# A change to a kernel

A Trainium2 kernel in raw Bass. Each change is traced through the code before it is run; then its result is given, and at the end why.

## The inputs

From the reference program:

~~~python
D_MODEL = 1024
BATCH = 1
SEQ = 256
DEPTH = 2
N_A = DEPTH // 2
N_B = DEPTH - N_A
N_DENSE = (DEPTH + 1) // 2
N_MOE = DEPTH // 2
N_MEM = 256
M_HEADS = 4
M_HEAD_DIM = 64
M_W = M_HEADS * M_HEAD_DIM
A_HEADS = 4
A_QK_DIM = 96
A_V_DIM = 192
A_CHUNK = 64
A_QK_W = A_HEADS * A_QK_DIM
A_V_W = A_HEADS * A_V_DIM
A_IN = 2 * A_QK_W + 2 * A_V_W + 2 * A_HEADS + M_W
MIX_A = A_V_W + M_W
B_HEADS = 6
Q_LORA = 384
KV_LORA = 256
QK_NOPE = 128
QK_ROPE = 64
V_HEAD = 128
B_QK_HEAD = QK_NOPE + QK_ROPE
B_IN = Q_LORA + M_W
MIX_B = B_HEADS * V_HEAD + M_W
ROPE_THETA = 10000.0
Q_BLOCK = 128
D_FF = 3584
N_EXPERTS = 8
TOP_K = 2
EPS = 1e-6
kernel_name = "yoco_mlstm_mla_memory_moe_block"
~~~

The reference program's inputs, by name, type and shape:

~~~text
x: float32 [1, 256, 1024]
mem: float32 [1, 256, 1024]
positions: int32 [1, 256]
a_norm: float32 [1, 1024]
a_w_in: float32 [1, 1024, 2568]
a_gate_bias: float32 [1, 8]
a_head_norm: float32 [1, 768]
a_w_out: float32 [1, 1024, 1024]
b_norm: float32 [1, 1024]
b_w_in: float32 [1, 1024, 640]
b_q_a_norm: float32 [1, 384]
b_w_uq: float32 [1, 384, 1152]
b_q_head_norm: float32 [1, 192]
b_w_out: float32 [1, 1024, 1024]
kv_norm: float32 [1024]
w_dkv: float32 [1024, 320]
kv_a_norm: float32 [256]
w_ukv: float32 [256, 1536]
k_head_norm: float32 [192]
mem_norm: float32 [2, 1024]
mem_w_kv: float32 [2, 1024, 512]
mem_q_norm: float32 [2, 64]
mem_k_norm: float32 [2, 64]
ffn_norm: float32 [2, 1024]
dense_w_gate_up: float32 [1, 1024, 7168]
dense_w_down: float32 [1, 3584, 1024]
moe_router: float32 [1, 1024, 8]
moe_w_gate_up: float32 [1, 8, 1024, 7168]
moe_w_down: float32 [1, 8, 3584, 1024]
~~~

## The kernel

This version passes the check below. Parts that the changes do not touch are left out, as marked.

~~~python
from contextlib import ExitStack
import numpy as np
import concourse.bass as bass
from concourse import mybir
ALU = mybir.AluOpType
ACT = mybir.ActivationFunctionType
AX = mybir.AxisListType
F32 = mybir.dt.float32
FR = mybir.dt.float32r
I32 = mybir.dt.int32
U32 = mybir.dt.uint32
P = 128
# ... lines 13 to 18 stand in the diff
ROPE_THETA = 10000.0
def build(nc, T, out):
    SEQ, D = T["x"].shape[1:]
    NT = SEQ // P
    KD = D // P
    NMEM = T["mem"].shape[1]
    AH = T["a_gate_bias"].shape[1] // 2
    AV = T["a_head_norm"].shape[1] // AH
    MH, MD = 4, T["mem_q_norm"].shape[1]
    MW = MH * MD
    AIN = T["a_w_in"].shape[2]
    AQ = (AIN - 2 * AH * AV - 2 * AH - MW) // (2 * AH)
    QL = T["b_q_a_norm"].shape[1]
    KVL = T["kv_a_norm"].shape[0]
    QKH = T["b_q_head_norm"].shape[1]
    BH = T["b_w_uq"].shape[2] // QKH
# ... lines 35 to 38 left out
    NE = T["moe_router"].shape[2]
# ... lines 40 to 42 left out
    PASSES = -(-SEQ // CAP)
    x_d, mem_d = T["x"][0], T["mem"][0]
    def rows(w):
        return w.rearrange("(k p) n -> p k n", p=P)
# ... lines 47 to 49 left out
    aqw, avw = AH * AQ, AH * AV
    o_k, o_v, o_o, o_g = aqw, 2 * aqw, 2 * aqw + avw, 2 * aqw + 2 * avw
    hv = avw // 2
    HD = D // 2
    stream = [
# ... lines 55 to 61 left out
    NB = FF // FB
    PER = 3 * NB
    KH = KD // 2
# ... lines 65 to 80 left out
    FFN0 = len(stream)
# ... lines 82 to 89 left out
    place, before_it, filled_at = [], [], []
# ... lines 91 to 100 left out
    E0 = at
# ... lines 102 to 104 left out
    with ExitStack() as ctx:
        def sb(name, shape, dt=F32):
            return ctx.enter_context(nc.sbuf_tensor(name, shape, dt))
        sems = {}
        def S(name):
            if name not in sems:
                sems[name] = ctx.enter_context(nc.semaphore(name))
            return sems[name]
        PS = ctx.enter_context(nc.psum_tensor("PS", [P, 8, 512], F32))
        ring = sb("ring", [P, SLOTS * SLOT])
        whi = sb("whi", [P, CUTS, SLOT], FR)
        wlo = sb("wlo", [P, CUTS, SLOT], FR)
        xhi = sb("xhi", [P, KD, SEQ], FR)
        xlo = sb("xlo", [P, KD, SEQ], FR)
        hhi = sb("hhi", [P, 2, SEQ], FR)
        hlo = sb("hlo", [P, 2, SEQ], FR)
        xres = sb("xres", [P, NT, D])
        xn = sb("xn", [P, NT, D])
# ... lines 123 to 127 left out
        ones = sb("ones", [P, P])
        mask_kq = sb("mask_kq", [P, P])
        mask_qk = sb("mask_qk", [P, P])
        before = sb("before", [P, P])
        sel = sb("sel", [AH, AH, P])
        NG = 7 * KD + avw // P + QL // P + KVL // P + 4
        gains = sb("gains", [P, NG])
        hg = sb("hg", [P, 2 * QKH])
        bias_i = sb("bias_i", [AH, 1])
        bias_f = sb("bias_f", [AH, 1])
# ... lines 138 to 141 left out
        posi = sb("posi", [P, NT], I32)
# ... lines 143 to 150 left out
        router = sb("router", [P, KD, NE])
        arena = sb("arena", [P, 10240])
        def carve(at, *shape):
            n = int(np.prod(shape))
            v = arena[:, at:at + n]
            if len(shape) == 1:
                return v
            names = "abcd"[:len(shape)]
            return v.rearrange(f"p ({' '.join(names)}) -> p {' '.join(names)}",
                               **{c: s for c, s in zip(names, shape)})
# ... lines 161 to 172 left out
        grow = arena[0:NG, A0:A0 + P]
        hrow = arena[0:1, A0 + P:A0 + P + 2 * QKH]
# ... lines 175 to 191 left out
        cqT = carve(4480, 3, SEQ)
        kTn = carve(2304, BH, SEQ)
        kTr = arena[0:ROPE, 3840:3840 + BH * SEQ].rearrange("p (h s) -> p h s", h=BH)
        kF = carve(5760, NT * BH, QKH)
        zS = carve(8064, NT, KVL + ROPE)
        mqT1 = carve(8704, 2, SEQ)
        qTn = xT[:, 0:BH, :]
        qTr = xflat[0:ROPE, 0:BH * SEQ].rearrange("p (h s) -> p h s", h=BH)
        vF = mix[:, :, :].rearrange("p a b -> p (a b)")[:, 0:NT * BH * VH].rearrange("p (t h b) -> p t h b", t=NT, b=VH)
# ... lines 201 to 211 stand in the diff
        lg = carve(o, NT, NE); o += NT * NE
        m8 = carve(o, NT, 8); o += NT * 8
        idxf = carve(o, NT, 8); o += NT * 8
        idx8 = arena[:, o:o + NT * 8].bitcast(U32).rearrange("p (a b) -> p a b", a=NT); o += NT * 8
        oh1 = carve(o, NT, NE); o += NT * NE
        oh2 = carve(o, NT, NE); o += NT * NE
        chosen = carve(o, NT, NE); o += NT * NE
        keys = carve(o, NT, NC); o += NT * NC
        combs = carve(o, NT, NC); o += NT * NC
        gt2 = carve(o, 16); o += 16
        assert o <= 9728
        cnt_i = sb("cnt_i", [P, 1], I32)
        NORMS = ["mem", "x0", "mk0", "mk1", "mq0", "hm", "x1", "x2", "ckv", "cq", "mq1", "kh", "qh", "x3"]
        nidx = {n: i for i, n in enumerate(NORMS)}
# ... lines 226 to 251 left out
        def sq_of(name):
# ... lines 253 to 255 left out
            assert at + n <= arena.shape[1]
            base = arena[:, at:at + n]
            if len(v.shape) == 4:
                return base.rearrange("p (a b c) -> p a b c", a=v.shape[1], b=v.shape[2])
            return base.rearrange("p (a b) -> p a b", a=v.shape[1])
        def bcast(ap, n):
            return bass.AP(ap.tensor, ap.offset, [list(d) for d in ap.ap] + [[0, n]])
        gcol = {}
# ... lines 264 to 270 stand in the diff
        TR = [
            ("mem", memS, 0, [(memT[:, 0], "mem0"), (memT[:, 1], "mem1")]),
            ("x0", xn, 4, [(xT, "a_norm")]),
            ("mix0", mix, 0, [(xT, "head")]),
            ("x1", xn, 0, []),
            ("x2", xn, 0, [(xTk, "kv_norm"), (xT, "b_norm")]),
            ("mix1", mix, 0, [(xT, None)]),
# ... lines 278 to 287 stand in the diff
        KQT = [(full[:, 2 * g:2 * g + 2, :], n, 0) for a, b in ((kTn, kTr), (qTn, qTr))
               for full, n in ((a, P), (b, ROPE)) for g in range(BH // 2)]
        KQT = [(dst, n, u % 8) for u, (dst, n, _) in enumerate(KQT)]
        PTB = [6, 7, 0, 1, 2]
        REST = range(2, NB - 2, 2)
        def count(i, per_ffn, r, per_block, const):
            if r is not None:
                const = r * (2 * per_block) + const
            return const if i is None else i * per_ffn + const
        def cuts_before(i):
            return 0 if i is None else PER
# ... lines 299 to 311 left out
        def _(sp):
            def fill_big(h, view):
                k, n = view.shape[1:]
                sp.dma_start(ring[:, h * SLOT:h * SLOT + k * n].rearrange("p (k n) -> p k n", k=k), view).then_inc(S(f"slot_full{h}"), 16)
            def fill_ffn(h, gu, dn, n):
                for view, k, ks, ns in ffn_parts(gu, dn, n):
# ... lines 318 to 329 stand in the diff
                    fill_ffn(place[n], T["dense_w_gate_up"][0], T["dense_w_down"][0], n - FFN0)
                else:
                    fill_big(place[n], view)
            def load_experts(p):
                with sp.Fori(0, NE) as e:
                    gu = T["moe_w_gate_up"][0][bass.ds(e, 1), :, :].rearrange("e d n -> (e d) n")
                    dn = T["moe_w_down"][0][bass.ds(e, 1), :, :].rearrange("e d n -> (e d) n")
# ... lines 337 to 347 stand in the diff
                sp.dma_start(out[0].rearrange("(t p) d -> p t d", p=P)[:, t], xres[:, t]).then_inc(S("stored"), 16)
            sp.wait_ge(S("stored"), 16 * NT)
        @block.gpsimd
        def _(pool):
            c = S("consts")
            pool.memset(ident[:, :], 0.0).then_inc(c, 1)
            pool.memset(ones[:, :], 1.0).then_inc(c, 1)
# ... lines 355 to 359 left out
            def rstd_of(name):
                e, g = nidx[name], groups(name)
                if e > 1:
                    pool.wait_ge(S("scaled"), e - 1)
# ... lines 364 to 379 left out
            pool.affine_select(out=sel[:, :, :], in_=sel[:, :, :], compare_op=ALU.not_equal, fill=1.0, base=0,
                               pattern=[[-1, AH], [0, P]], channel_multiplier=1).then_inc(c, 1)
# ... lines 382 to 384 left out
            inv = (1.0 / np.float32(ROPE_THETA) ** (np.arange(0, ROPE, 2, dtype=np.float32) / np.float32(ROPE))
                   ).astype(np.float32)
            for j in range(HR):
                last = pool.memset(invf[:, j:j + 1], float(inv[j]))
# ... lines 389 to 425 stand in the diff
                    act.wait_ge(S("rstds"), e - 1)
                if name not in OWN_SUMS:
                    if squares_no[name] > 1:
                        act.wait_ge(S("sums"), e)
                    nc.scalar.activation(sq_of(name), v, ACT.Square, scale=float(w) ** -0.5).then_inc(S("squares"), 1)
                    return
                n = groups(name) * w
                junk = {"mem": arena[:, 2048:2048 + n], "kh": whi[:, 0:2, :].rearrange("p a b -> p (a b)")[:, 0:n],
                        "qh": wlo[:, 0:2, :].rearrange("p a b -> p (a b)")[:, 0:n]}.get(name, xflat)
# ... lines 435 to 440 stand in the diff
                    act.wait_ge(S("through"), count(i, PER, r, 3, const))
                h = ((E0 if i is not None else 0) + n) % SLOTS
                base = filled_at[FFN0 + n] if i is None else BASE_FILLS[h] + 32 * (n // SLOTS + 1)
                if r is not None:
                    base = r * 32 + base
                act.wait_ge(S(f"slot_full{h}"), base if i is None else i * EXPERT_FILLS + base)
                nc.scalar.activation(whi[:, n % CUTS, :], ring[:, h * SLOT:(h + 1) * SLOT], ACT.Copy).then_inc(S("highs"), 1)
            def block(i, b, nt, r=None):
                for n in cut_item(b):
# ... lines 450 to 463 stand in the diff
            def swiglu(i, nt):
                hi_of(i, 0)
                for b in (0, 1):
                    block(i, b, nt)
                with act.Fori(0, len(REST)) as r:
                    for b in (2, 3):
                        block(i, b, nt, r)
                for b in (NB - 2, NB - 1):
                    block(i, b, nt)
            def evict(name):
                i, (_, _, bank, dsts) = tidx[name], TR[tidx[name]]
                for b in (0, 2):
                    act.wait_ge(S("transposed"), 4 * i + b + 1)
                    for dst, g in dsts:
                        for k in (2 * b, 2 * b + 1):
                            s = k_gain(name, g, k)
                            last = nc.scalar.activation(dst[:, k, :], PS[:, bank + b, (k % 2) * SEQ:(k % 2 + 1) * SEQ], ACT.Copy,
                                                        scale=1.0 if s is None else s)
                    last.then_inc(S("evicted_even"), 1)
            def mem_softmax(l, bank):
# ... lines 484 to 492 left out
                for b in range(2):
                    act.wait_ge(S("mem_pt"), 4 * l + 2 * b + 1)
                    nc.scalar.activation(mPT[:, b, 0:2].rearrange("p h m q -> p (h m q)"), PS[:, 2 * b, :],
                                         ACT.Copy).then_inc(S("mem_pt_even"), 1)
            act.wait_ge(S("mem_in"), 16)
            square("mem")
            act.wait_ge(S("x_in"), 16)
            square("x0")
            act.wait_ge(S("gains"), 2)
            evict("mem")
            evict("x0")
            for l in range(2):
                act.wait_ge(S("through"), through(f"memkv{l}"))
                act.wait_ge(S("transposed"), 4)
                nc.scalar.activation(kS[:, l], PS[:, 2 * l:2 * l + 2, 0:MW], ACT.Copy).then_inc(S("kS"), 1)
                nc.scalar.activation(memv[:, l], PS[:, 2 * l:2 * l + 2, MW:2 * MW], ACT.Copy).then_inc(S("memv"), 1)
# ... lines 509 to 512 left out
            act.wait_ge(S("bias_in"), 32)
            nc.scalar.activation(gi, PS[0:AH, 4, 0:SEQ], ACT.Identity, bias=bias_i[:, :]).then_inc(S("gate_in"), 1)
            nc.scalar.activation(gf, PS[0:AH, 4, SEQ:2 * SEQ], ACT.Identity, bias=bias_f[:, :]).then_inc(S("gate_in"), 1)
            nc.scalar.activation(mqS, PS[:, 5, :].rearrange("p (t n) -> p t n", t=NT), ACT.Copy).then_inc(S("mqS"), 1)
            act.wait_ge(S("gate_abs"), 1)
            nc.scalar.activation(gt, gt, ACT.Exp, scale=-1.0).then_inc(S("gate_exp"), 1)
# ... lines 519 to 532 left out
            nc.scalar.activation(gem, gm, ACT.Exp, scale=-1.0).then_inc(S("gate_em"), 1)
# ... lines 534 to 545 left out
            for k in range(KD):
                if k % 2 == 0:
                    act.wait_ge(S("transposed"), 4 * tidx["x1"] + k // 2 + 1)
                last = nc.scalar.activation(xhi[:, k, :], PS[:, k // 2, (k % 2) * SEQ:(k % 2 + 1) * SEQ], ACT.Copy,
                                            scale=k_gain("x1", "ffn0", k))
# ... lines 551 to 560 left out
            nc.scalar.activation(zS, PS[:, 4:6, 0:KVL + ROPE], ACT.Copy).then_inc(S("zS"), 1)
            act.wait_ge(S("through"), through("cq"))
            nc.scalar.activation(cqS, PS[:, 6:8, 0:QL], ACT.Copy).then_inc(S("cqS"), 1)
            act.wait_ge(S("through"), through("mq"))
            nc.scalar.activation(mqS1, PS[:, 0, :].rearrange("p (t n) -> p t n", t=NT), ACT.Copy).then_inc(S("mqS"), 1)
# ... lines 566 to 591 left out
            for u, (dst, rws, bank) in enumerate(KQT):
                if u % 2 == 0:
                    act.wait_ge(S("kq_t"), u + 1)
                    nc.scalar.activation(dst, PS[0:rws, bank, :].rearrange("p (h s) -> p h s", h=2), ACT.Copy).then_inc(S("kq_even"), 1)
            act.wait_ge(S("att_max"), 1)
            for h in range(BH):
                for t, (c0, c1) in enumerate(((0, P), (P, 3 * P))):
                    last = nc.scalar.activation(Pb[:, h, c0:c1], PS[:, h, c0:c1], ACT.Exp, bias=sbias[:, t * BH + h:t * BH + h + 1],
                                                scale=float(QKH) ** -0.5, accum_out=ssum[:, t * BH + h:t * BH + h + 1])
                last.then_inc(S("att_exp"), 1)
            for u, bank in enumerate(PTB):
                if u % 2 == 0:
                    act.wait_ge(S("att_pt"), u + 1)
                    n = min(512, BH * 384 - 512 * u)
                    nc.scalar.activation(PT.rearrange("p a b -> p (a b)")[:, 512 * u:512 * u + n], PS[:, bank, 0:n],
                                         ACT.Copy).then_inc(S("att_pt_even"), 1)
            mem_softmax(1, 4)
            evict("mix1")
            act.wait_ge(S("x_sum"), 3)
            square("x3")
            evict("x3")
            act.wait_ge(S("top2"), 1)
# ... lines 614 to 626 stand in the diff
            def tr(dst, src):
                return nc.tensor.transpose(dst, src, ident[0:src.shape[0], 0:src.shape[0]])
            def slot(name, *shape):
                n = item[name]
                pe.wait_ge(S(f"slot_full{place[n]}"), filled_at[n])
                at = place[n] * SLOT
                return ring[:, at:at + int(np.prod(shape))].rearrange("p (k n) -> p k n", k=shape[0])
            def transposes(name):
                _, src, bank, _ = TR[tidx[name]]
                for b in range(4):
                    for k in (2 * b, 2 * b + 1):
                        for t in range(NT):
                            last = tr(PS[:, bank + b, (k % 2) * SEQ + t * P:(k % 2) * SEQ + (t + 1) * P], src[:, t, k * P:(k + 1) * P])
                    last.then_inc(S("transposed"), 1)
# ... lines 641 to 661 left out
            def mem_attention_out(l):
# ... lines 663 to 671 left out
                for t in range(NT):
                    for h in range(MH):
                        for m in range(2):
                            last = mm(PS[:, 4, (t * MH + h) * MD:(t * MH + h + 1) * MD], lhsT=mPT[:, t, h, m, :],
                                      rhs=memv[:, l, m, h * MD:(h + 1) * MD], start=(m == 0), stop=(m == 1))
                last.then_inc(S("mem_out"), 1)
            def project_out(names):
                for hh, name in enumerate(names):
# ... lines 680 to 690 stand in the diff
            evicted("mem")
            for l in range(2):
                w = slot(f"memkv{l}", KD, 2 * MW)
                natural([(2 * l, 0), (2 * l + 1, 0)], memT[:, l], w, 2 * MW).then_inc(S("through"), 1)
            evicted("x0")
            w = slot("gmq", KD, 2 * AH + MW)
            for half in range(2):
                for k in range(KD):
                    mm(PS[0:AH, 4, half * SEQ:(half + 1) * SEQ], lhsT=w[:, k, half * AH:(half + 1) * AH], rhs=xT[:, k, :],
                       start=(k == 0), stop=(k == KD - 1))
            natural([(5, 0), (5, MW)], xT, w, MW, c0=2 * AH).then_inc(S("through"), 1)
# ... lines 702 to 720 left out
            for l in range(2):
                pe.wait_ge(S("scaled"), nidx[f"mk{l}"] + 1)
# ... lines 723 to 726 left out
            pe.wait_ge(S("scaled"), nidx["mq0"] + 1)
# ... lines 728 to 753 left out
            for h in range(AH):
                pe.wait_ge(S("weights"), h + 1)
                if h == 0:
                    pe.wait_ge(S("decay"), AH)
# ... lines 758 to 768 left out
            pe.wait_ge(S("scaled"), nidx["x1"] + 1)
            transposes("x1")
            def three(out_, xh, xl, wh, wl, first, last):
                mm(out_, lhsT=xh, rhs=wh, start=first, stop=False)
# ... lines 773 to 784 stand in the diff
                                         wlo[:, j, k * W:(k + 1) * W], h == 0 and k == 0, h == 1 and k == KH - 1)
                    last.then_inc(S("through"), 1)
            def down(i, b, nt, r=None):
                j = cut_weights(i, dn_item(b), r)
                pe.wait_ge(S("h_low"), count(i, NB, r, 1, blocks_before(i) + b + 1))
                for kk in range(2):
                    for t in range(nt):
                        for hh in range(2):
                            x_, c0 = slice(t * P, (t + 1) * P), kk * D + hh * HD
                            last = three(PS[:, 4 + 2 * t + hh, :], hhi[:, kk, x_], hlo[:, kk, x_], whi[:, j, c0:c0 + HD],
                                         wlo[:, j, c0:c0 + HD], b == 0 and kk == 0, b == NB - 1 and kk == 1)
                last.then_inc(S("through"), 1)
            def turn_hidden(i, b, nt, r=None):
                pe.wait_ge(S("h_ready"), count(i, NB, r, 1, blocks_before(i) + b + 1))
                for kk in range(2):
# ... lines 800 to 806 stand in the diff
                turn_hidden(i, 0, nt)
# ... lines 808 to 813 stand in the diff
                        down(i, b - 1, nt, r)
                        turn_hidden(i, b, nt, r)
                for b in (NB - 2, NB - 1):
                    gate_up(i, b, nt)
                    if b == NB - 1 and after_last:
# ... lines 819 to 828 stand in the diff
            evicted("x2")
            w = slot("dkv", KD, KVL + ROPE)
            natural([(4, 0), (5, 0)], xTk, w, KVL + ROPE).then_inc(S("through"), 1)
            w = slot("cq", KD, QL)
            natural([(6, 0), (7, 0)], xT, w, QL).then_inc(S("through"), 1)
            w = slot("mq", KD, MW)
            natural([(0, 0), (0, MW)], xT, w, MW).then_inc(S("through"), 1)
            pe.wait_ge(S("scaled"), nidx["ckv"] + 1)
# ... lines 837 to 840 left out
            pe.wait_ge(S("scaled"), nidx["cq"] + 1)
# ... lines 842 to 845 left out
            pe.wait_ge(S("scaled"), nidx["mq1"] + 1)
# ... lines 847 to 863 left out
            for u, (dst, rws, bank) in enumerate(KQT):
                who, part = ("k", u) if u < 6 else ("q", u - 6)
# ... lines 866 to 909 left out
            pe.wait_ge(S("scaled"), nidx["x3"] + 1)
            transposes("x3")
            evicted("x3")
            pe.wait_ge(S("router_in"), 16)
            natural([(2, 0), (2, NE)], xT, router, NE).then_inc(S("logits"), 1)
            pe.wait_ge(S("chosen"), 1)
            mm(PS[:, 3, 0:NE], lhsT=before[:, :], rhs=chosen[:, 0], start=True, stop=True)
            mm(PS[:, 3, NE:2 * NE], lhsT=ones[:, :], rhs=chosen[:, 0], start=True, stop=False)
            mm(PS[:, 3, NE:2 * NE], lhsT=before[:, :], rhs=chosen[:, 1], start=False, stop=True)
            mm(PS[:, 3, 2 * NE:3 * NE], lhsT=ones[:, :], rhs=chosen[:, 0], start=True, stop=False)
            mm(PS[:, 3, 2 * NE:3 * NE], lhsT=ones[:, :], rhs=chosen[:, 1], start=False, stop=True).then_inc(S("ranks"), 1)
            def gather(last_sem="gathered"):
                for k in range(KD):
                    for t in range(NT):
                        last = mm(PS[:, 6 + k // 4, (k % 4) * CAP:(k % 4 + 1) * CAP], lhsT=xn[:, t, k * P:(k + 1) * P],
# ... lines 925 to 943 stand in the diff
                    i = p * NE + e
                    def next_tokens():
                        pe.wait_ge(S("dispatch"), i + 2)
# ... lines 947 to 957 stand in the diff
        def _(dve):
            v = nc.vector
            chain = [0]
            def then(ins):
# ... lines 962 to 964 left out
            def norm(name, gain=None):
# ... lines 966 to 980 left out
                last.then_inc(S("scaled"), 1)
            def evict(name):
                i, (_, _, bank, dsts) = tidx[name], TR[tidx[name]]
                for b in (1, 3):
                    dve.wait_ge(S("transposed"), 4 * i + b + 1)
                    for dst, g in dsts:
                        for k in (2 * b, 2 * b + 1):
                            s, src = k_gain(name, g, k), PS[:, bank + b, (k % 2) * SEQ:(k % 2 + 1) * SEQ]
                            if s is None:
                                last = v.tensor_copy(dst[:, k, :], src)
                            else:
                                last = v.tensor_scalar(dst[:, k, :], src, s, None, ALU.mult)
                    last.then_inc(S("evicted_odd"), 1)
# ... lines 994 to 1026 stand in the diff
                for b in (NB - 2, NB - 1):
                    block(i, b, nt)
            def mem_max(l, bank):
                dve.wait_ge(S("mem_scores"), l + 1)
# ... lines 1031 to 1034 left out
                v.tensor_scalar(sbias[:, 0:8], smax[:, 0:8], -float(MD) ** -0.5, None, ALU.mult).then_inc(S("mem_max"), 1)
# ... lines 1036 to 1039 left out
            def mem_out(l):
# ... lines 1041 to 1043 left out
                v.tensor_tensor(nat(mix[:, :, D - MW:D], MD), PS[:, 4, :].rearrange("p (t h n) -> p t h n", t=NT, h=MH),
                                bcast(srec[:, 0:8].rearrange("p (a b) -> p a b", a=NT), MD), ALU.mult).then_inc(S("mixed"), 1)
# ... lines 1046 to 1053 left out
            v.tensor_copy(gains[:, :], PS[:, 7, 0:NG]).then_inc(S("gains"), 1)
            v.tensor_copy(hg[:, :], PS[:, 6, 0:2 * QKH]).then_inc(S("gains"), 1)
            dve.wait_ge(S("gains"), 2)
# ... lines 1057 to 1062 left out
            v.scalar_tensor_tensor(out=gt, in0=gf, scalar=-1.0, in1=gf, op0=ALU.mult, op1=ALU.max).then_inc(S("gate_abs"), 1)
# ... lines 1064 to 1071 left out
            v.tensor_scalar(gneg, gM, -1.0, None, ALU.mult).then_inc(S("gate_neg"), 1)
# ... lines 1073 to 1085 left out
            for l in range(2):
                dve.wait_ge(S("memk_t"), l + 1)
                g = gcol[f"memk{l}"]
                v.tensor_scalar(memkT[:, l], PS[:, 2 + l, :].rearrange("p (a s) -> p a s", a=2), gains[:, g:g + 1], None,
                                ALU.mult).then_inc(S("memkT"), 1)
            dve.wait_ge(S("mq_t"), 1)
            g = gcol["memq0"]
            v.tensor_scalar(mqT, PS[:, 4, :].rearrange("p (a s) -> p a s", a=2), gains[:, g:g + 1], None,
                            ALU.mult).then_inc(S("mqT"), 1)
            dve.wait_ge(S("gate_t"), 1)
            v.tensor_copy(gN[:, :, :, :].rearrange("p a b c -> p (a b c)"), PS[:, 5, 0:2 * NT * AH]).then_inc(S("gN"), 1)
            dve.wait_ge(S("scaled"), nidx["mq0"] + 1)
            for h in range(AH):
                dve.wait_ge(S("decay"), h + 1)
                dve.wait_ge(S("kq"), h + 1)
                v.tensor_tensor(PmT[:, h, :], PS[:, 4 + h, 0:384], Dm[:, h, :], ALU.mult).then_inc(S("weights"), 1)
            dve.wait_ge(S("num"), AH)
# ... lines 1103 to 1115 left out
            dve.wait_ge(S("scaled"), nidx["hm"] + 1)
# ... lines 1117 to 1123 left out
            for k in range(KD):
# ... lines 1125 to 1129 left out
                if k % 2 == 1:
                    last.then_inc(S("x1_low"), 1)
            TWO_PI = 2.0 * np.pi
            part, left = [], TWO_PI
# ... lines 1134 to 1139 left out
            dve.wait_ge(S("pos_in"), 16)
# ... lines 1141 to 1182 left out
            for name, full, g0 in (("kh", kF4, 0), ("qh", qF4, QKH)):
                norm(name, hg[:, g0:g0 + QKH])
                dve.wait_ge(S("scaled"), nidx[name] + 1)
# ... lines 1186 to 1198 left out
            v.tensor_scalar(sbias[:, 0:2 * BH], smax[:, 0:2 * BH], -float(QKH) ** -0.5, None, ALU.mult).then_inc(S("att_max"), 1)
# ... lines 1200 to 1220 left out
            dve.wait_ge(S("iota"), 1)
# ... lines 1222 to 1251 left out
            then(v.tensor_scalar(keys[:, :, 0:NE], keys[:, :, 0:NE], -4096.0, None, ALU.add))
            for q in range(1, PASSES + 1):
                last = v.tensor_scalar(keys[:, :, q * NE:(q + 1) * NE], keys[:, :, 0:NE], -float(q * CAP), None, ALU.add)
            then(last)
            then(v.tensor_reduce(gt2[:, 10:11], PS[:, 3, 2 * NE:3 * NE], AX.X, ALU.max))
            then(v.tensor_scalar(gt2[:, 11:12], gt2[:, 10:11], float(CAP), 1.0, ALU.is_gt, ALU.add))
            for q in range(2, PASSES):
                then(v.scalar_tensor_tensor(out=gt2[:, 11:12], in0=gt2[:, 10:11], scalar=float(q * CAP), in1=gt2[:, 11:12],
# ... lines 1260 to 1278 stand in the diff
                    xv = xres[:, t].rearrange("p (a b) -> p a b", a=2)
                    v.tensor_tensor(xv, PS[:, (6, 1)[t]:(6, 1)[t] + 2, :], xv, ALU.add).then_inc(S(sem), 1)
            gathered(0)
            with dve.Fori(0, passes) as p:
# ... lines 1283 to 1290 stand in the diff
          "mem_norm", "mem_w_kv", "mem_q_norm", "mem_k_norm", "ffn_norm", "dense_w_gate_up", "dense_w_down",
          "moe_router", "moe_w_gate_up", "moe_w_down"]
def kernel(**inputs):
    import concourse.bacc as bacc
# ... lines 1295 to 1301 left out
    shape = arrays["in_x"].shape
# ... lines 1303 to 1306 left out
~~~

## The check

Each version is built for the chip and then run in the instruction-level simulator with its race detector on. The run must end, and the outputs must be finite and agree with the reference within bounds. A version can fail by a data race, a semaphore race, a deadlock, NaN or inf, wrong values, a read of memory that it has not written, or a refusal by the build. The simulator fills memory that was never written with NaN and refuses most reads of bytes that still belong to an earlier tile.

## Change 1, to the kernel above

~~~diff
--- before.py
+++ after.py
@@ -13,6 +13,7 @@
 EPS = 1e-6
 SLOTS = 6
 SLOT = 2048
+POOL_COLS = 384
 CUTS = 3
 CAP = 128
 NEG = -float(2.0 ** 100)
@@ -201,11 +202,14 @@
         Pb = carve(5760, BH, 384)
         PT = carve(0, BH, 384)
         o = 2 * NT * FB
-        xe = carve(o, KD, CAP); o += KD * CAP
         Sx = carve(o, NT, CAP); o += NT * CAP
-        Sw = carve(o, NT, CAP); o += NT * CAP
-        y = carve(o, D); o += D
-        G = carve(o, NT, P); o += NT * P
+        combe = carve(o, NT); o += NT
+        zeros = carve(o, P); o += P
+        gate = carve(o, 1); o += 1
+        g1row = arena[0:1, o:o + D]; o += D
+        xe_ = slice(0, CAP)
+        yhi, ylo = xhi[:, :, P:2 * P], xlo[:, :, P:2 * P]
+        G = hhi[:, :, P:2 * P]
         NC = (PASSES + 1) * NE
         iota = carve(o, CAP); o += CAP
         iotai = arena[:, o:o + CAP].bitcast(I32); o += CAP
@@ -264,7 +268,7 @@
         at = 0
         for name, n in (("a_norm", KD), ("b_norm", KD), ("kv_norm", KD), ("mem0", KD), ("mem1", KD), ("ffn0", KD),
                         ("ffn1", KD), ("head", avw // P), ("q_a", QL // P), ("kv_a", KVL // P),
-                        ("memq0", 1), ("memk0", 1), ("memq1", 1), ("memk1", 1)):
+                        ("memq0", 1), ("memq1", 1), ("memk0", 1), ("memk1", 1)):
             gcol[name] = at
             at += n
         assert at == NG
@@ -278,10 +282,6 @@
             ("x3", xn, 0, [(xT, "ffn1")]),
         ]
         tidx = {t[0]: i for i, t in enumerate(TR)}
-        def trans_gain(name, g, k):
-            if g is None or (g == "head" and k >= avw // P):
-                return None
-            return gains[:, gcol[g] + k:gcol[g] + k + 1]
         block = ctx.enter_context(nc.Block())
         UNITS = [(kind, t, g) for kind in ("kv", "q") for t in range(NT) for g in range(BH // 2)]
         UNITS = [(kind, t, g, u % 8) for u, (kind, t, g) in enumerate(UNITS)]
@@ -318,12 +318,33 @@
                     dst = ring[:, h * SLOT:(h + 1) * SLOT].rearrange("p (k n) -> p k n", k=k)
                     sp.dma_start(dst[:, ks, ns], view).then_inc(S(f"slot_full{h}"), 16)
             sp.dma_start(memS, mem_d.rearrange("(t p) d -> p t d", p=P)).then_inc(S("mem_in"), 16)
-            sp.wait_ge(S("mem_in"), 16)
-            sp.wait_ge(S("x_in"), 16)
+            sp.dma_start(xres[:, :, :], x_d.rearrange("(t p) d -> p t d", p=P)).then_inc(S("x_in"), 16)
+            for name, v in (("a_norm", T["a_norm"][0]), ("b_norm", T["b_norm"][0]), ("kv_norm", T["kv_norm"]),
+                            ("mem0", T["mem_norm"].rearrange("l d -> (l d)")), ("ffn0", T["ffn_norm"].rearrange("l d -> (l d)")),
+                            ("head", T["a_head_norm"][0]), ("q_a", T["b_q_a_norm"][0]), ("kv_a", T["kv_a_norm"])):
+                k = v.shape[0] // P
+                sp.dma_start(grow[gcol[name]:gcol[name] + k, :], v.rearrange("(k p) -> k p", p=P)).then_inc(S("gain_in"), 16)
+            for name, v in (("memq0", T["mem_q_norm"]), ("memk0", T["mem_k_norm"])):
+                for h in range(2):
+                    sp.dma_start(grow[gcol[name]:gcol[name] + 2, h * MD:(h + 1) * MD], v).then_inc(S("gain_in"), 16)
+            sp.dma_start(hrow[:, 0:QKH], T["k_head_norm"].rearrange("(a n) -> a n", a=1)).then_inc(S("gain_in"), 16)
+            sp.dma_start(hrow[:, QKH:2 * QKH], T["b_q_head_norm"]).then_inc(S("gain_in"), 16)
+            fill_big(place[0], stream[0][1])
+            gb = T["a_gate_bias"].rearrange("a n -> n a")
+            sp.dma_start(bias_i[:, :], gb[0:AH]).then_inc(S("bias_in"), 16)
+            sp.dma_start(bias_f[:, :], gb[AH:2 * AH]).then_inc(S("bias_in"), 16)
+            for n in (1, 2):
+                fill_big(place[n], stream[n][1])
+            sp.dma_start(posi[:, :], T["positions"][0].rearrange("(t p) -> p t", p=P),
+                         allow_slow_non_contiguous=True).then_inc(S("pos_in"), 16)
+            sp.dma_start(router[:, :, :], rows(T["moe_router"][0])).then_inc(S("router_in"), 16)
             for n, (name, view) in enumerate(stream):
+                if n < 3:
+                    continue
                 for m in before_it[n]:
                     if stream[m][1] is None:
                         sp.wait_ge(S("lows"), m - FFN0 + 1)
+                        sp.wait_ge(S("pool_lows"), m - FFN0 + 1)
                     else:
                         sp.wait_ge(S("through"), m + 1)
                 if view is None:
@@ -337,11 +358,14 @@
                     i = e if p is None else p * NE + e
                     for n in range(PER):
                         sp.wait_ge(S("lows"), i * PER + (PER + n - SLOTS + 1))
+                        sp.wait_ge(S("pool_lows"), i * PER + (PER + n - SLOTS + 1))
                         fill_ffn((E0 + n) % SLOTS, gu, dn, n)
             sp.wait_ge(S("through"), NS)
+            sp.dma_start(g1row, T["ffn_norm"][1:2]).then_inc(S("g1_in"), 16)
+            load_experts(None)
             sp.wait_ge(S("routed"), 1)
             passes = sp.value_load(cnt_i[0:1, 0:1], min_val=1, max_val=PASSES)
-            with sp.Fori(0, passes) as p:
+            with sp.Fori(1, passes) as p:
                 load_experts(p)
             for t in range(NT):
                 sp.wait_ge(S("x_final"), t + 1)
@@ -389,37 +413,32 @@
             last.then_inc(S("freqs"), 1)
             rstd_of("hm")
             rstd_of("x1")
+            def lo_of(i, n, r=None):
+                pool.wait_ge(S("highs"), count(i, PER, r, 3, cuts_before(i) + n + 1))
+                h = ((E0 if i is not None else 0) + n) % SLOTS
+                m = SLOT - POOL_COLS
+                pool.tensor_tensor(wlo[:, n % CUTS, m:SLOT], ring[:, h * SLOT + m:(h + 1) * SLOT], whi[:, n % CUTS, m:SLOT].bitcast(F32),
+                                   ALU.subtract).then_inc(S("pool_lows"), 1)
+            def swiglu(i):
+                with pool.Fori(0, PER // SLOTS) as r:
+                    for n in range(SLOTS):
+                        lo_of(i, n, r)
+            swiglu(None)
             for name in ("x2", "ckv", "cq", "mq1", "kh", "qh"):
                 rstd_of(name)
             rstd_of("x3")
             pool.iota(iotai, pattern=[[1, CAP]], base=0, channel_multiplier=0).then_inc(S("iota_i"), 1)
             pool.wait_ge(S("iota_i"), 1)
             pool.tensor_copy(iota, iotai).then_inc(S("iota"), 1)
-            pool.memset(G, 0.0).then_inc(S("G_ready"), 1)
+            pool.memset(gate, 0.0).then_inc(S("zeros"), 1)
+            pool.memset(zeros, 0.0).then_inc(S("zeros"), 1)
+            pool.wait_ge(S("routed"), 1)
+            passes = pool.value_load(cnt_i[0:1, 0:1], min_val=1, max_val=PASSES)
+            with pool.Fori(0, passes) as p:
+                with pool.Fori(0, NE) as e:
+                    swiglu(p * NE + e)
         @block.scalar
         def _(act):
-            G0 = gcol
-            vec = [("a_norm", T["a_norm"][0]), ("b_norm", T["b_norm"][0]), ("kv_norm", T["kv_norm"]),
-                   ("mem0", T["mem_norm"][0]), ("mem1", T["mem_norm"][1]), ("ffn0", T["ffn_norm"][0]),
-                   ("ffn1", T["ffn_norm"][1]), ("head", T["a_head_norm"][0]), ("q_a", T["b_q_a_norm"][0]),
-                   ("kv_a", T["kv_a_norm"])]
-            act.dma_start(xres[:, :, :], x_d.rearrange("(t p) d -> p t d", p=P)).then_inc(S("x_in"), 16)
-            for name, v in vec:
-                k = v.shape[0] // P
-                act.dma_start(grow[G0[name]:G0[name] + k, :], v.rearrange("(k p) -> k p", p=P)).then_inc(S("gain_in"), 16)
-            for name, v in (("memq0", T["mem_q_norm"][0]), ("memk0", T["mem_k_norm"][0]),
-                            ("memq1", T["mem_q_norm"][1]), ("memk1", T["mem_k_norm"][1])):
-                for h in range(2):
-                    act.dma_start(grow[G0[name]:G0[name] + 1, h * MD:(h + 1) * MD],
-                                  v.rearrange("(a n) -> a n", a=1)).then_inc(S("gain_in"), 16)
-            act.dma_start(hrow[:, 0:QKH], T["k_head_norm"].rearrange("(a n) -> a n", a=1)).then_inc(S("gain_in"), 16)
-            act.dma_start(hrow[:, QKH:2 * QKH], T["b_q_head_norm"]).then_inc(S("gain_in"), 16)
-            gb = T["a_gate_bias"].rearrange("a n -> n a")
-            act.dma_start(bias_i[:, :], gb[0:AH]).then_inc(S("bias_in"), 16)
-            act.dma_start(bias_f[:, :], gb[AH:2 * AH]).then_inc(S("bias_in"), 16)
-            act.dma_start(posi[:, :], T["positions"][0].rearrange("(t p) -> p t", p=P),
-                          allow_slow_non_contiguous=True).then_inc(S("pos_in"), 16)
-            act.dma_start(router[:, :, :], rows(T["moe_router"][0])).then_inc(S("router_in"), 16)
             def square(name):
                 e, (v, dst, w) = nidx[name], nview[name]
                 if e > 1:
@@ -435,6 +454,13 @@
                 for g in range(groups(name)):
                     last = nc.scalar.activation(junk[:, g * w:(g + 1) * w], v[:, g], ACT.Square, scale=float(w) ** -0.5, accum_out=sums(name)[:, g:g + 1])
                 last.then_inc(S("sums"), 1)
+            def y_high():
+                nc.scalar.activation(yhi, PS[:, 4:6, :].rearrange("p a (k n) -> p (a k) n", n=P), ACT.Copy,
+                                     scale=gate[:, 0:1]).then_inc(S("y_high"), 1)
+            def x_high(i):
+                act.wait_ge(S("gathered"), i + 1)
+                nc.scalar.activation(xhi[:, :, xe_], PS[:, 6:8, :].rearrange("p a (k n) -> p (a k) n", n=CAP),
+                                     ACT.Copy).then_inc(S("xhi_ready"), 1)
             def hi_of(i, n, r=None):
                 const = items_before(i) + n - CUTS + 1
                 if i is not None or n >= CUTS or r is not None:
@@ -450,14 +476,13 @@
                     hi_of(i, n, r)
                 if b == 0 and i is not None:
                     act.wait_ge(S("through"), count(i, PER, r, 3, NS))
-                    nc.scalar.activation(y.rearrange("p (a b) -> p a b", a=2), PS[:, 4:6, :], ACT.Copy).then_inc(S("y_ready"), 1)
+                    y_high()
                 act.wait_ge(S("through"), count(i, PER, r, 3, items_before(i) + gu_item(b) + 2))
                 nc.scalar.activation(sil[:, 0:nt], PS[:, 0:nt, 0:FB], ACT.Silu).then_inc(S("silu"), 1)
                 if 3 * b + 3 < PER:
                     hi_of(i, 3 * b + 3, r)
                 if b == NB - 1 and i is not None:
-                    act.wait_ge(S("xe_ready"), i + 2)
-                    nc.scalar.activation(xhi[:, :, 0:CAP], xe, ACT.Copy).then_inc(S("xhi_ready"), 1)
+                    x_high(i + 1)
                 act.wait_ge(S("h_turned"), count(i, NB, r, 1, blocks_before(i) + b + 1))
                 src = PS[:, 3, :].rearrange("p (a s) -> p a s", a=2)
                 nc.scalar.activation(hhi[:, :, 0:nt * P], src[:, :, 0:nt * P], ACT.Copy).then_inc(S("h_high"), 1)
@@ -614,13 +639,12 @@
             nc.scalar.activation(gt2[:, 2:4], gt2[:, 0:2], ACT.Exp).then_inc(S("gate2_exp"), 1)
             act.wait_ge(S("routed"), 1)
             passes = act.value_load(cnt_i[0:1, 0:1], min_val=1, max_val=PASSES)
-            act.wait_ge(S("xe_ready"), 1)
-            nc.scalar.activation(xhi[:, :, 0:CAP], xe, ACT.Copy).then_inc(S("xhi_ready"), 1)
+            x_high(0)
             with act.Fori(0, passes) as p:
                 with act.Fori(0, NE) as e:
                     swiglu(p * NE + e, 1)
             act.wait_ge(S("through"), passes * (NE * PER) + NS)
-            nc.scalar.activation(y.rearrange("p (a b) -> p a b", a=2), PS[:, 4:6, :], ACT.Copy).then_inc(S("y_ready"), 1)
+            y_high()
         @block.tensor
         def _(pe):
             mm = nc.tensor.matmul
@@ -680,11 +704,11 @@
                     w = slot(name, KD, HD)
                     natural([(4 + hh, 0), (6 + hh, 0)], xT, w, HD).then_inc(S("through"), 1)
             pe.wait_ge(S("ident"), 1)
-            pe.wait_ge(S("gain_in"), 16 * 20)
+            pe.wait_ge(S("scaled"), nidx["mem"] + 1)
+            transposes("mem")
+            pe.wait_ge(S("gain_in"), 16 * 14)
             tr(PS[:, 7, 0:NG], grow)
             mm(PS[:, 6, 0:2 * QKH], lhsT=ones[0:1, :], rhs=hrow, start=True, stop=True).then_inc(S("gains_t"), 1)
-            pe.wait_ge(S("scaled"), nidx["mem"] + 1)
-            transposes("mem")
             pe.wait_ge(S("scaled"), nidx["x0"] + 1)
             pe.wait_ge(S("gains"), 2)
             transposes("x0")
@@ -773,12 +797,15 @@
                 mm(out_, lhsT=xh, rhs=wl, start=False, stop=False)
                 return mm(out_, lhsT=xl, rhs=wh, start=False, stop=last)
             def cut_weights(i, n, r=None):
+                pe.wait_ge(S("pool_lows"), count(i, PER, r, 3, cuts_before(i) + n + 1))
                 pe.wait_ge(S("lows"), count(i, PER, r, 3, cuts_before(i) + n + 1))
                 return n % CUTS
             def gate_up(i, b, nt, r=None):
                 for h in range(2):
                     j = cut_weights(i, gu_item(b) + h, r)
                     for k in range(KH):
+                        if i is None and b == 0 and k % 2 == 0:
+                            pe.wait_ge(S("x1_low"), (h * KH + k) // 2 + 1)
                         for t in range(nt):
                             x_ = slice(t * P, (t + 1) * P)
                             last = three(PS[:, t, :], xhi[:, h * KH + k, x_], xlo[:, h * KH + k, x_], whi[:, j, k * W:(k + 1) * W],
@@ -800,7 +827,7 @@
                     for t in range(nt):
                         last = tr(PS[:, 3, kk * SEQ + t * P:kk * SEQ + (t + 1) * P], hn[:, t, kk * P:(kk + 1) * P])
                 last.then_inc(S("h_turned"), 1)
-            def swiglu(i, nt, after_first=None, after_last=None, at_end=None):
+            def swiglu(i, nt, after_first=None, after_second=None, after_last=None):
                 gate_up(i, 0, nt)
                 if after_first:
                     after_first()
@@ -808,6 +835,8 @@
                 gate_up(i, 1, nt)
                 down(i, 0, nt)
                 turn_hidden(i, 1, nt)
+                if after_second:
+                    after_second()
                 with pe.Fori(0, len(REST)) as r:
                     for b in (2, 3):
                         gate_up(i, b, nt, r)
@@ -819,10 +848,7 @@
                         after_last()
                     down(i, b - 1, nt)
                     turn_hidden(i, b, nt)
-                if at_end:
-                    at_end()
                 down(i, NB - 1, nt)
-            pe.wait_ge(S("x1_low"), 4)
             swiglu(None, NT)
             pe.wait_ge(S("scaled"), nidx["x2"] + 1)
             transposes("x2")
@@ -925,19 +951,26 @@
                                   rhs=Sx[:, t, :], start=(t == 0), stop=(t == NT - 1))
                 last.then_inc(S("gathered"), 1)
             def combine(i):
-                pe.wait_ge(S("y_ready"), i + 1)
+                pe.wait_ge(S("y_low"), i + 1)
                 pe.wait_ge(S("G_ready"), i + 1)
                 for t in range(NT):
                     for hh in range(2):
-                        last = mm(PS[:, (6, 1)[t] + hh, :], lhsT=G[:, t, :], rhs=y[:, hh * HD:(hh + 1) * HD],
-                                  start=True, stop=True)
+                        for part in (yhi, ylo):
+                            last = mm(PS[:, (6, 1)[t] + hh, :].rearrange("p (k n) -> p k n", n=P), lhsT=G[:, t, :],
+                                      rhs=part[:, hh * KH:(hh + 1) * KH, :], start=part is yhi, stop=part is ylo)
                     last.then_inc(S("combined"), 1)
-            pe.wait_ge(S("G_ready"), 1)
+            pe.wait_ge(S("g1_in"), 16)
             for hh in range(2):
-                mm(PS[:, 4 + hh, :], lhsT=G[:, 0, :], rhs=xn[:, 0, hh * HD:(hh + 1) * HD], start=True, stop=True)
+                last = mm(PS[:, 6 + hh, :], lhsT=ones[0:1, :], rhs=g1row[:, hh * HD:(hh + 1) * HD], start=True, stop=True)
+            last.then_inc(S("g1_rows"), 1)
+            pe.wait_ge(S("zeros"), 2)
+            for hh in range(2):
+                last = mm(PS[:, 4 + hh, :], lhsT=zeros, rhs=xn[:, 0, hh * HD:(hh + 1) * HD], start=True, stop=True)
+            last.then_inc(S("x3_read"), 1)
             pe.wait_ge(S("routed"), 1)
             passes = pe.value_load(cnt_i[0:1, 0:1], min_val=1, max_val=PASSES)
             pe.wait_ge(S("dispatch"), 1)
+            pe.wait_ge(S("x3_gained"), 1)
             gather()
             with pe.Fori(0, passes) as p:
                 with pe.Fori(0, NE) as e:
@@ -947,11 +980,14 @@
                         pe.wait_ge(S("added"), i * NT + NT)
                         gather()
                     def turn_gates():
+                        pe.wait_ge(S("added"), i * NT + NT)
                         for t in range(NT):
-                            last = tr(PS[:, 2, t * P:(t + 1) * P], Sw[:, t, :])
+                            tr(PS[:, 2, t * P:(t + 1) * P], Sx[:, t, :])
+                        for t in range(NT):
+                            last = mm(PS[:, 2, SEQ:SEQ + 1], lhsT=Sx[:, t, :], rhs=combe[:, t:t + 1], start=(t == 0), stop=(t == NT - 1))
                         last.then_inc(S("G_turned"), 1)
                     pe.wait_ge(S("xlo_ready"), i + 1)
-                    swiglu(i, 1, lambda: combine(i), next_tokens, turn_gates)
+                    swiglu(i, 1, lambda: combine(i), turn_gates, next_tokens)
             pe.wait_ge(S("xlo_ready"), passes * NE + 1)
             combine(passes * NE)
         @block.vector
@@ -994,33 +1030,43 @@
             def lo_of(i, n, r=None):
                 dve.wait_ge(S("highs"), count(i, PER, r, 3, cuts_before(i) + n + 1))
                 h = ((E0 if i is not None else 0) + n) % SLOTS
-                v.tensor_tensor(wlo[:, n % CUTS, :], ring[:, h * SLOT:(h + 1) * SLOT], whi[:, n % CUTS, :].bitcast(F32),
+                m = SLOT - POOL_COLS
+                v.tensor_tensor(wlo[:, n % CUTS, 0:m], ring[:, h * SLOT:h * SLOT + m], whi[:, n % CUTS, 0:m].bitcast(F32),
                                 ALU.subtract).then_inc(S("lows"), 1)
             def block(i, b, nt, r=None):
                 for n in cut_item(b):
                     lo_of(i, n, r)
+                if b == 0 and i is not None:
+                    y_low(i)
                 dve.wait_ge(S("silu"), count(i, NB, r, 1, blocks_before(i) + b + 1))
                 v.tensor_tensor(hn[:, 0:nt], PS[:, 0:nt, FB:2 * FB], sil[:, 0:nt], ALU.mult).then_inc(S("h_ready"), 1)
                 if 3 * b + 3 < PER:
                     lo_of(i, 3 * b + 3, r)
                 if b == 0 and i is not None:
                     add(i, "added")
-                if b == 1 and i is not None:
-                    for t in range(NT):
-                        v.tensor_scalar(Sx[:, t], iota, keys[:, t, bass.ds(i + 1, 1)], None, ALU.is_equal)
-                        last = v.tensor_scalar(Sw[:, t], iota, keys[:, t, bass.ds(i, 1)], combs[:, t, bass.ds(i, 1)],
-                                               ALU.is_equal, ALU.mult)
-                    last.then_inc(S("dispatch"), 1)
                 if b == NB - 1 and i is not None:
                     gathered(i + 1)
                 dve.wait_ge(S("h_high"), count(i, NB, r, 1, blocks_before(i) + b + 1))
                 src = PS[:, 3, :].rearrange("p (a s) -> p a s", a=2)
                 v.tensor_tensor(hlo[:, :, 0:nt * P], src[:, :, 0:nt * P], hhi[:, :, 0:nt * P].bitcast(F32),
                                 ALU.subtract).then_inc(S("h_low"), 1)
+            def y_low(i):
+                dve.wait_ge(S("y_high"), i + 1)
+                v.scalar_tensor_tensor(out=ylo, in0=PS[:, 4:6, :].rearrange("p a (k n) -> p (a k) n", n=P), scalar=gate[:, 0:1],
+                                       in1=yhi.bitcast(F32), op0=ALU.mult, op1=ALU.subtract).then_inc(S("y_low"), 1)
+            def next_dispatch(i):
+                dve.wait_ge(S("G_turned"), i + 1)
+                v.tensor_copy(G, PS[:, 2, 0:SEQ].rearrange("p (t s) -> p t s", t=NT)).then_inc(S("G_ready"), 1)
+                v.tensor_copy(gate, PS[:, 2, SEQ:SEQ + 1])
+                for t in range(NT):
+                    last = v.tensor_scalar(Sx[:, t], iota, keys[:, t, bass.ds(i + 1, 1)], None, ALU.is_equal)
+                v.tensor_copy(combe, combs[:, :, bass.ds(i + 1, 1)].rearrange("p t a -> p (t a)")).then_inc(S("dispatch"), 1)
             def swiglu(i, nt):
                 lo_of(i, 0)
                 for b in (0, 1):
                     block(i, b, nt)
+                if i is not None:
+                    next_dispatch(i)
                 with dve.Fori(0, len(REST)) as r:
                     for b in (2, 3):
                         block(i, b, nt, r)
@@ -1260,19 +1306,24 @@
                                             op0=ALU.is_gt, op1=ALU.add))
             v.tensor_copy(cnt_i[:, :], gt2[:, 11:12]).then_inc(S("routed"), 1)
             for t in range(NT):
-                last = v.tensor_scalar(Sx[:, t], iota, keys[:, t, 0:1], None, ALU.is_equal)
-            last.then_inc(S("dispatch"), 1)
+                v.tensor_scalar(Sx[:, t], iota, keys[:, t, 0:1], None, ALU.is_equal)
+            v.tensor_copy(combe, combs[:, :, 0]).then_inc(S("dispatch"), 1)
+            dve.wait_ge(S("zeros"), 2)
+            for t in range(NT):
+                last = v.tensor_copy(G[:, t, :], zeros)
+            last.then_inc(S("G_ready"), 1)
+            dve.wait_ge(S("g1_rows"), 1)
+            dve.wait_ge(S("x3_read"), 1)
+            for t in range(NT):
+                last = v.tensor_tensor(xn[:, t].rearrange("p (a b) -> p a b", a=2), PS[:, 6:8, :],
+                                       xn[:, t].rearrange("p (a b) -> p a b", a=2), ALU.mult)
+            last.then_inc(S("x3_gained"), 1)
             dve.wait_ge(S("routed"), 1)
             passes = dve.value_load(cnt_i[0:1, 0:1], min_val=1, max_val=PASSES)
             def gathered(i):
-                dve.wait_ge(S("gathered"), i + 1)
-                for b in range(2):
-                    g = gcol["ffn1"] + 4 * b
-                    last = v.tensor_tensor(xe[:, 4 * b:4 * b + 4, :], PS[:, 6 + b, 0:4 * CAP].rearrange("p (k n) -> p k n", k=4),
-                                           bcast(gains[:, g:g + 4], CAP), ALU.mult)
-                last.then_inc(S("xe_ready"), 1)
                 dve.wait_ge(S("xhi_ready"), i + 1)
-                v.tensor_tensor(xlo[:, :, 0:CAP], xe, xhi[:, :, 0:CAP].bitcast(F32), ALU.subtract).then_inc(S("xlo_ready"), 1)
+                v.tensor_tensor(xlo[:, :, xe_], PS[:, 6:8, :].rearrange("p a (k n) -> p (a k) n", n=CAP),
+                                xhi[:, :, xe_].bitcast(F32), ALU.subtract).then_inc(S("xlo_ready"), 1)
             def add(i, sem):
                 for t in range(NT):
                     dve.wait_ge(S("combined"), i * NT + (t + 1))
@@ -1283,8 +1334,7 @@
                 with dve.Fori(0, NE) as e:
                     i = p * NE + e
                     swiglu(i, 1)
-                    dve.wait_ge(S("G_turned"), i + 1)
-                    v.tensor_copy(G, PS[:, 2, 0:SEQ].rearrange("p (t s) -> p t s", t=NT)).then_inc(S("G_ready"), 1)
+            y_low(passes * NE)
             add(passes * NE, "x_final")
 _NAMES = ["x", "mem", "positions", "a_norm", "a_w_in", "a_gate_bias", "a_head_norm", "a_w_out", "b_norm", "b_w_in",
           "b_q_a_norm", "b_w_uq", "b_q_head_norm", "b_w_out", "kv_norm", "w_dkv", "kv_a_norm", "w_ukv", "k_head_norm",
~~~

### Trace

**Step 1, hunks in order.**
- Constants: `POOL_COLS = 384`.
- Arena: `xe`, `Sw`, `y` go; `combe`, `zeros`, `gate`, `g1row` come. `yhi`/`ylo` are columns 128:256 of `xhi`/`xlo`, and `G` those of `hhi`.
- `gcol`: memq1 before memk0. `trans_gain` removed.
- SP: takes the input DMAs from ACT, waits `pool_lows`, loads `g1row`, loads pass 0 early, then runs `Fori(1, passes)`.
- Pool: `lo_of` on the last 384 columns; memsets of `gate`, `zeros`; expert loop.
- ACT: DMAs removed; `y_high`, `x_high`.
- PE: mem transposes before gains; `pool_lows`; `x1_low` waits inside `gate_up`; `combine` in two parts; g1 rows in banks 6, 7; `turn_gates` moved.
- DVE: `y_low`, `next_dispatch`, `x3_gained`; `gathered` shortened.

**Step 2, gains.** DMA count is 8 + 4 + 2 = 14, matching `16 * 14`. "mem0" has 2048/128 = 16 rows, covering mem0 and mem1; ffn0 likewise. With the new order `gcol["memq0"]` and the next row are both q rows, so `[2, 64]` sources fit. Every shared semaphore here is waited at its full total. The first three ring items carry `slot_full`; their `before_it` lists are in omitted lines.

**Step 3, PE reorder.** Mem transposes use banks 0-3, gains 7 and 6, x0 banks 4-7 after `gains` 2. Could DVE wait for `gains_t` before norm("mem")? The order of those two DVE calls is left out, so nothing printed shows a cycle.

**Step 4, Pool lows.** FB = 256 gives NB = 14, PER = 42, and 42 // 6 = 7 trips of six. Trip r waits `highs` at 6r+n+1: 1..6, then 19..24 at r = 3, then 37..42. Slots and `n % 3` repeat each six, so ACT's indices match. Does Pool overwrite `wlo` still read by PE? `highs` for n follows ACT's `through` wait for n-3, so that read is over. `whi` is not replaced under Pool, since PE's `through` follows its `pool_lows` wait. SP refills only after both `lows` and `pool_lows`. DVE covers 0:1664 and Pool 1664:2048, with no overlap. All of Pool's operands are in SBUF, which it can reach.

**Step 5, x1 waits.** `x1_low` is awaited as 1, 2, 3, 4. At k = 0, t = 1 the matmul writes bank 1, where x1's k = 2, 3 stand. With only `x1_low` 1 that would overwrite unread data. But `cut_weights` comes first and waits `lows` 1. DVE issues that in swiglu, which must follow its x1 loop: block 0 needs `silu`, which needs PE, which needs `x1_low` 4. ACT's `highs` 1 follows its x1 copies for the same reason. The Trainium skill's PSUM page calls the ScalarE and VectorE queues strict FIFO, so `lows` 1 already covers all reads of banks 0-3. The race closes on `pe.wait_ge(S("lows"), ...)`.

**Step 6, arena.** Sx 1024:1280, combe :1282, zeros :1410, gate 1410, g1row 1411:2435 on partition 0, iota from 2435. The later tiles stay well below 9728. The g1row DMA follows `through` NS, after PE's reads of `PT`. Would square("x3") write there? Its `junk` default is `xflat`; whether x3 is in `OWN_SUMS`, and `sq_of`'s offsets, are left out.

**Step 7, x3 gain.** PE writes rows of g1 in banks 6, 7, then zeros in 4, 5. DVE waits `g1_rows` and `x3_read` before changing `xn`; `gather` waits `x3_gained`. Router transposes precede both on PE. Matmul K = 1 uses float32 on both sides.

**Step 8, first expert.** `gate` is 0, and ACT reaches it through `gathered` 1, `x3_gained`, `zeros` 2. `y_high` reads banks 4, 5; `y_low` follows it; `combine(0)` waits `y_low` 1 and `G_ready` 1; only later does `down(0)` restart banks 4, 5. Both combine operands are float32r, `[P, 4, 128]` against 512 columns, with start on `yhi` and stop on `ylo`.

**Step 9, turn_gates.** It waits `added` 2i+2, so bank 2 has been read. The two transposes precede the gate pair; the t = 0 start clears bits but not data, by the skill's PSUM page, and t = 1 adds in column 256. DVE, after blocks 0 and 1, waits `G_turned` i+1, copies G and gate, then refills Sx and combe. PE's reads of the old Sx (gather, turn_gates) are over. No cycle: PE reaches turn_gates after `turn_hidden(1)`, whose `h_ready` DVE gave in block 1.

**Step 10, is gate copied after `G_ready`, so could bank 2 be overwritten?** `combine(i+1)` also waits `y_low` i+2, a later DVE instruction. ACT's next `y_high` follows x_high(i+1), hence `gathered`, hence `dispatch` i+2, which follows the gate copy. DVE's overwrite of gate follows `y_high` by `y_low`'s wait. The gate used at i is that of expert i-1, and so is G.

**Step 11, tokens.** At b = 13 ACT has waited for the last gate-up, then `gathered` i+2; PE gathers just after that gate-up. `xhi` 0:128 is therefore free. Bank 6, 7 reads by ACT then DVE are chained by `xhi_ready`, and `xlo_ready` gates the next `combine`.

**Step 12, ends.** The last `keys` index is passes·8 ≤ 16, below 24; keys q = PASSES is written. `combs` filling is left out, but the final combe is never consumed. After the loop `y_high`, `y_low` and `G_ready` all reach passes·8+1. With one pass SP's `Fori(1, passes)` must run no trip; its entry test is not printed. The `"p t a -> p (t a)"` merge has a unit `a`, with no printed rule against it.

**Step 13, forecast.** No certain fault was found. The riskiest new access is gate_up's bank 1 write against the x1 reads, closed by the `lows` wait. The remaining doubts are unseen lines, the zero-trip loop and the early g1row DMA. A pass is expected.

Verdict before the run: it passes the check (chance of passing: 70 in 100).

### Result

The version deadlocked.

~~~text
DeadlockException: Deadlock detected!
simulate(): machine quiescent with 5 timeline(s) still parked — deadlock:
  The program has branches, so an instruction said to be still to come may never run.
  Core 0: SP is stuck at I-986 (EventSemaphore, just before kernel.py:319): lows (Sem113) is 378 and must be >= 379. Everything found on this core that adds to it has run; DVE I-4843 (TensorTensor, kernel.py:1034) is the last in program order.
  Core 0: DVE is stuck at I-4884 (EventSemaphore, just after kernel.py:1331): barrier_Pool_Activation_PE_DVE_SP_release (Sem97) is 0 and must be >= 1. PL I-4889 (EventSemaphore) would add 4, but comes 1 instruction after I-4888, where PL is stuck.
  Core 0: PL is stuck at I-4888 (EventSemaphore): barrier_Pool_Activation_PE_DVE_SP_gather (Sem96) is 3 and must be >= 4. SP I-4885 (Drain, just after kernel.py:372) would add 1, but comes 222 instructions after I-986, where SP is stuck.
  Core 0: ACT is stuck at I-4880 (EventSemaphore, just after kernel.py:458): barrier_Pool_Activation_PE_DVE_SP_release (Sem97) is 0 and must be >= 1. PL I-4889 (EventSemaphore) would add 4, but comes 1 instruction after I-4888, where PL is stuck.
  Core 0: PE is stuck at I-4882 (EventSemaphore, just after kernel.py:959): barrier_Pool_Activation_PE_DVE_SP_release (Sem97) is 0 and must be >= 1. PL I-4889 (EventSemaphore) would add 4, but comes 1 instruction after I-4888, where PL is stuck.
~~~

## Trying a fix

SP at I-986 wants `lows` 379 and DVE has ended at 378. That total is 42 cuts of the dense block plus 8·42, so exactly one pass ran. SP's wait is `i * PER + (PER + n - SLOTS + 1)`; i = 8, n = 6 gives 336 + 43 = 379. SP is therefore inside `load_experts(p)` with p = 1, although `passes` is 1: `with sp.Fori(1, passes) as p:` ran its body once on an empty range. Items 0 to 5 needed only 373 to 378 and passed; the other engines wait at the closing barrier. Step 12 left this entry test open. A repair that keeps the early load can start the first expert's loads before `routed` yet give the dynamic loop at least one real trip. Shifting the loads by `SLOTS` items does both; returning the whole loop behind `routed` would lose the early load.

~~~diff
--- before.py
+++ after.py
@@ -352,24 +352,29 @@
                 else:
                     fill_big(place[n], view)
-            def load_experts(p):
-                with sp.Fori(0, NE) as e:
-                    gu = T["moe_w_gate_up"][0][bass.ds(e, 1), :, :].rearrange("e d n -> (e d) n")
-                    dn = T["moe_w_down"][0][bass.ds(e, 1), :, :].rearrange("e d n -> (e d) n")
-                    i = e if p is None else p * NE + e
-                    for n in range(PER):
-                        sp.wait_ge(S("lows"), i * PER + (PER + n - SLOTS + 1))
-                        sp.wait_ge(S("pool_lows"), i * PER + (PER + n - SLOTS + 1))
-                        fill_ffn((E0 + n) % SLOTS, gu, dn, n)
+            def load_items(which, i, first, end):
+                gu = T["moe_w_gate_up"][0][which, :, :].rearrange("e d n -> (e d) n")
+                dn = T["moe_w_down"][0][which, :, :].rearrange("e d n -> (e d) n")
+                for n in range(first, end):
+                    sp.wait_ge(S("lows"), i * PER + (PER + n - SLOTS + 1))
+                    sp.wait_ge(S("pool_lows"), i * PER + (PER + n - SLOTS + 1))
+                    fill_ffn((E0 + n) % SLOTS, gu, dn, n)
             sp.wait_ge(S("through"), NS)
             sp.dma_start(g1row, T["ffn_norm"][1:2]).then_inc(S("g1_in"), 16)
-            load_experts(None)
+            load_items(slice(0, 1), 0, 0, SLOTS)
             sp.wait_ge(S("routed"), 1)
             passes = sp.value_load(cnt_i[0:1, 0:1], min_val=1, max_val=PASSES)
-            with sp.Fori(1, passes) as p:
-                load_experts(p)
+            with sp.Fori(0, passes) as p:
+                with sp.Fori(0, NE - 1) as e:
+                    load_items(bass.ds(e, 1), p * NE + e, SLOTS, PER)
+                    load_items(bass.ds(e + 1, 1), p * NE + e + 1, 0, SLOTS)
+                load_items(slice(NE - 1, NE), p * NE + (NE - 1), SLOTS, PER)
+                load_items(slice(0, 1), p * NE + NE, 0, SLOTS)
             for t in range(NT):
                 sp.wait_ge(S("x_final"), t + 1)
                 sp.dma_start(out[0].rearrange("(t p) d -> p t d", p=P)[:, t], xres[:, t]).then_inc(S("stored"), 16)
             sp.wait_ge(S("stored"), 16 * NT)
+            for n in range(SLOTS):
+                h = (E0 + n) % SLOTS
+                sp.wait_ge(S(f"slot_full{h}"), passes * (NE * EXPERT_FILLS) + (BASE_FILLS[h] + 32))
         @block.gpsimd
         def _(pool):
~~~

Both dynamic ranges now hold at least one real trip. With one pass the last six fills wait for at most 336 + 42 = 378, which both `lows` and `pool_lows` reach. They land in slots nobody reads again, and SP waits for them, 32 per slot. New risks are the `e + 1` index and those closing counts, which rest on left-out definitions. All engines but SP had reached the end, so wrong values are the main hidden danger. Chance of passing: 80 in 100.

The patched version passed the check.

The run bears out the cause: with the empty range gone, the check passes; on a chip the patched version was not run. The patch cures the fault and keeps the six loads ahead of `routed`. It gives up economy: six closing fills bring expert 0's items into slots that nobody reads. Its final `slot_full` counts use `EXPERT_FILLS` and `BASE_FILLS`, whose definitions are left out; no run tested that wait alone.

## Why change 1 failed

The deciding rule comes from the runs: a runtime `Fori` whose start equals its end still runs its body once here. Likely the builder tests only after the body. Before the change the loop was `Fori(0, passes)`, and `min_val=1` always gave it a real trip, as in the other engines' loops. If the same loop form reaches a chip, the wait is equally unsatisfiable and a chip would hang (not run).

The trace in hindsight. Step 12 reached the place: "With one pass SP's `Fori(1, passes)` must run no trip; its entry test is not printed." It left the question there, and step 13 counted it as a residual doubt beside a 70 percent pass.

The consequence could have been worked out from printed lines. The count `gt2[:, 11:12]` is built from 1 upwards and `min_val=1` admits it, so start equal to end is a legal case. The other printed loops bounded by `passes` or `NE` start at 0 and have at least one trip. The trace never compared the waits of a stray trip with the final total of `lows`.

Step 4's 42 items per block holds. The early `g1row` DMA named in step 13 also stands in the patched version, so it did not fail the check there.

To carry over. When the range of a runtime loop can be empty, as when a first pass is peeled off and `Fori(0, passes)` becomes `Fori(1, passes)`, work out what happens at the smallest admitted count: if the body runs once anyway, compare its waits with the semaphores' final totals.
